# Adaptive-norm block with pooling, attention and convolution branches, gated output projection

A Trainium2 kernel in raw Bass, and a series of changes to it. Each change is traced through the code, then its result is given.

SP streams the weight loads through six `raw` slots, and `BEFORE`, `shifts` and `raws` tell it when a slot is free again. For each piece ScalarE writes a high half into the four-deep ring `wh`, VectorE writes the remainder into `wl`, and TensorE adds three products per tile into PSUM. The opening normalises and transposes `x`, builds the scale and shift of each quarter from `w_ada`, and runs the first seven chunks quarter by quarter, keeping partial sums in `part`. Later pieces feed the pooling, attention and convolution branches, the gates, the output projection with its residual, and the final norm. Orders between engines, and reads after writes within ScalarE, VectorE or Pool, are kept by explicit semaphore waits, with `chained` covering the short vector and Pool sequences.

## The inputs

The reference program's inputs, by name, type and shape:

~~~text
x: float32 [1, 256, 2048]
c: float32 [1, 2048]
norm_g: float32 [1, 2048]
w_ada: float32 [1, 2048, 6144]
b_ada: float32 [1, 6144]
w_in: float32 [1, 2048, 13824]
pool_w: float32 [1, 4, 256, 256]
pool_scale: float32 [1, 1024]
attn_sink: float32 [1, 16]
conv_dw: float32 [1, 31, 1024]
conv_dw_b: float32 [1, 1024]
conv_ln_g: float32 [1, 1024]
conv_ln_b: float32 [1, 1024]
conv_pw: float32 [1, 1024, 1024]
w_branch_pool: float32 [1, 1024, 2048]
w_branch_attn: float32 [1, 1024, 2048]
w_branch_conv: float32 [1, 1024, 2048]
w_out: float32 [1, 2048, 2048]
final_g: float32 [2048]
~~~

## The kernel

This version passes the check below. Parts that the changes do not touch are left out, as marked.

~~~python
import concourse.bass as bass
from concourse import mybir
from contextlib import ExitStack
P = 128
D_MODEL, SEQ = 2048, 256
TH = SEQ // P
KT = D_MODEL // P
COLS = 512
PK = 4
RING = 4
EPS = 1e-6
BRANCH = 1024
BT = BRANCH // P
TAPS = 31
HEADS, KV_HEADS, HEAD_DIM = 16, 4, 64
GROUP = HEADS // KV_HEADS
CHUNK = 64
WINDOWS = (2, 4, 8, 16)
PAD = 16
SLOT = TAPS - 1 + SEQ
COL_POOL_U, COL_POOL_Z, COL_Q, COL_KV, COL_ATTN_Z = 0, 1024, 2048, 3072, 3584
COL_CONV_A, COL_CONV_B, COL_CONV_Z, COL_GATES = 4608, 5632, 6656, 7680
MASKED = -1e30
V_NORM_G, V_B_ADA, V_POOL_SCALE, V_DW_B, V_LN_G, V_LN_B, V_ROWS = 0, 16, 64, 72, 80, 88, 96
CHUNKS = [("a0", 4), ("b0", 4), ("a1", 4), ("b1", 4), ("u0", 4), ("u1", 4), ("zp0", 4), ("zp1", 4),
# ... lines 26 to 30 left out
OPEN = ("a0", "b0", "a1", "b1", "u0", "u1", "zp0")
QUARTERS = 4
WIDTH = len(OPEN)
OPENING = WIDTH * QUARTERS
STAY = 2
NUM, CHUNK_OF, END = {}, {}, {}
# ... lines 37 to 41 left out
        END[_name] = _at + 1
    _m += _pieces
    if _name != "a1":
        NUM[_name] = _n
        _n += 1
M_END = _m
LOADS = [(_kind, 0, _i) for _kind in ("scale", "shift") for _i in range(4)]
for _k in range(QUARTERS):
    for _j in range(WIDTH):
        LOADS += [("weights", WIDTH * _k + _j, 0)]
        if _k + 1 < QUARTERS and 2 <= _j < 6:
            LOADS += [("shift", _k + 1, _j - 2), ("scale", _k + 1, _j - 2)]
GATE_AFTER = (112, 113, 115, 116, 118, 119, 121, 122, 124, 125, 127, 128, 130, 131, 133, 134)
# ... lines 55 to 58 left out
LOAD_OF = {load: g for g, load in enumerate(LOADS)}
RAWS = 6
SLOT_OF, BEFORE = [], []
_last = {_s: -1 for _s in range(RAWS)}
for _g in range(len(LOADS)):
# ... lines 64 to 66 left out
    _last[_s] = _g
def load_of(m):
    return LOAD_OF["weights", m, 0]
def landed(g):
    return 16 * sum(s == SLOT_OF[g] for s in SLOT_OF[:g + 1])
def shifts(g):
    return sum(load[0] == "shift" for load in LOADS[:g + 1])
def raws(g):
    return g + 1 - shifts(g)
TAPS_AT = {m: 4 for m in range(26, 88)}
QUAD = 32
def program(nc, a, out):
    F32 = mybir.dt.float32
    F32R = mybir.dt.float32r
    ALU = mybir.AluOpType
    ACT = mybir.ActivationFunctionType
    AX = mybir.AxisListType.X
    HALF = D_MODEL // 2
    base = 16512
    KB = 1024
    def at(name, shape, dt, offset):
        return nc.alloc_sbuf_tensor_at(name, shape, dt, offset=base + offset)
    act_h = at("act_h", [P, KT, SEQ], F32R, 0)
    act_l = at("act_l", [P, KT, SEQ], F32R, 16 * KB)
# ... lines 91 to 157 left out
    inv_den = small[:, 76:80]
    out_sums = small[:, 80:88]
    out_rstd = small[:, 88:90]
    out_sum = small[:, 90:92]
    x_var = small[:, 92:94]
    newton = small[:, 94:96]
    ctx = ExitStack()
    with ctx:
        def bank(name, shape):
            return ctx.enter_context(nc.psum_tensor(name, shape, F32))
        def sem(name):
            return ctx.enter_context(nc.semaphore(name))
        acc = [bank("acc_even", [P, TH, COLS]), bank("acc_odd", [P, TH, COLS])]
        pa = bank("side_a", [P, 2 * COLS])
        pb = bank("side_b", [P, 2 * COLS])
        pa_tok = pa[:, :].rearrange("p (h c) -> p h c", h=TH)
        pb_tok = pb[:, :].rearrange("p (h c) -> p h c", h=TH)
        x_loaded = [sem("x_low_loaded"), sem("x_high_loaded")]
        vec_loaded, tap_loaded = sem("vec_loaded"), sem("tap_loaded")
        c_loaded, sink_loaded, pool_w_loaded = sem("c_loaded"), sem("sink_loaded"), sem("pool_w_loaded")
        gate_b_loaded, x_res_loaded, final_loaded = sem("gate_b_loaded"), sem("x_res_loaded"), sem("final_loaded")
        stored = sem("stored")
        loaded = [sem(f"loaded_{s}") for s in range(RAWS)]
        high_done = sem("high_done")
        raw_done = sem("raw_done")
        shift_done = sem("shift_done")
        used = sem("used")
        acc_free = [sem("acc_even_free"), sem("acc_odd_free")]
        pool_chain, dve_chain = sem("pool_chain"), sem("dve_chain")
        ident_ready, consts_ready, pads_ready = sem("ident_ready"), sem("consts_ready"), sem("pads_ready")
        counts_ready = sem("counts_ready")
        vec_t, vec_ready, c_ready = sem("vec_transposed"), sem("vec_ready"), sem("c_ready")
# ... lines 190 to 227 left out
        SOURCE = {"a0": (w_in, COL_CONV_A), "a1": (w_in, COL_CONV_A + COLS), "b0": (w_in, COL_CONV_B),
# ... lines 229 to 241 left out
        def freed(name):
            return acc_free[NUM[name] % 2], NUM[name] // 2 + 1
        def sums_of(name):
            return acc[NUM[name] % 2] if name in NUM else pa_tok
        PARTS = WIDTH - STAY
        part_banks = [pa[:, 0:COLS], pa[:, COLS:2 * COLS], pb[:, COLS:2 * COLS]]
        def part_turn(m, h):
            return 2 * (PARTS * (m // WIDTH) + m % WIDTH - STAY) + h
        def scale_columns(q):
            return pb[:, 1:1 + PK] if q else pb[:, COLS:COLS + PK]
        def x_side(b):
            return acc[b % 2][:, :, :].rearrange("p h (t s) -> p (h t) s", s=SEQ)
        UNITS = 2 * KV_HEADS
        PAIRS = GROUP // 2
        def unit_pair(u):
            return u // 4
        def unit_heads(u):
            for n in range(GROUP):
                j = n // PAIRS
                yield n, j, 2 * unit_pair(u) + j, PAIRS * (u // 2 % 2) + n % PAIRS
        def score_step(u):
            return 71 + 2 * u
        @block.sync
        def _(sp):
            sp.dma_start(c_in, a["c"][0].rearrange("(p k) -> p k", k=KT)).then_inc(c_loaded, 16)
            for g, (kind, q, i) in enumerate(LOADS):
                if g == 1:
                    for h in range(TH):
                        sp.dma_start(x_tok[:, h, :], x_rows[:, h, :]).then_inc(x_loaded[h], 16)
                before = BEFORE[g]
                if before >= 0 and LOADS[before][0] == "shift":
                    sp.wait_ge(shift_done, shifts(before))
                elif before >= 0:
                    sp.wait_ge(raw_done, raws(before))
                if kind == "weights":
                    name, piece, _ = CHUNK_OF[q]
                    w, col = SOURCE[name]
                    k0 = PK * piece
                else:
                    w, k0 = w_ada, PK * i
                    col = COLS * q + {"shift": 0, "scale": D_MODEL, "gate": 2 * D_MODEL}[kind]
                first = 0
                if g == load_of(0):
                    first = PK // 2
                    sp.dma_start(raw[SLOT_OF[g]][:, 0:first, :], w[:, k0:k0 + first, col:col + COLS]
                                 ).then_inc(first_loaded, 16)
                sp.dma_start(raw[SLOT_OF[g]][:, first:PK, :], w[:, k0 + first:k0 + PK, col:col + COLS]
                             ).then_inc(loaded[SLOT_OF[g]], 16)
            for h in range(TH):
                sp.wait_ge(out_ready, h + 1)
                sp.dma_start(out_rows[:, h, 0:HALF], x_res[:, h, 0:HALF]).then_inc(stored, 16)
            sp.wait_ge(stored, 16 * 2 * TH)
        @block.gpsimd
        def _(pool):
            count = [0]
            def chained(ins):
                count[0] += 1
                ins.then_inc(pool_chain, 1)
                pool.wait_ge(pool_chain, count[0])
            chained(nc.gpsimd.memset(ident[:, :], 0.0))
            nc.gpsimd.affine_select(out=ident[:, :], in_=ident[:, :], compare_op=ALU.not_equal, fill=1.0,
                                    base=0, pattern=[[-1, P]], channel_multiplier=1).then_inc(ident_ready, 1)
            for row, name, rows in ((V_NORM_G, "norm_g", 16), (V_B_ADA, "b_ada", 48),
                                    (V_POOL_SCALE, "pool_scale", 8), (V_DW_B, "conv_dw_b", 8),
                                    (V_LN_G, "conv_ln_g", 8), (V_LN_B, "conv_ln_b", 8)):
                pool.dma_start(vec_rows[row:row + rows, :], a[name][0].rearrange("(r p) -> r p", p=P)
                               ).then_inc(vec_loaded, 16)
            tap_view = a["conv_dw"][0].rearrange("k (t c) -> (k t) c", c=P)
            for i in range(2):
                pool.dma_start(tap_rows[0:124, i, :], tap_view[124 * i:124 * (i + 1), :]).then_inc(tap_loaded, 16)
            pool.dma_start(sinks, a["attn_sink"][0, :].partition_broadcast(P)).then_inc(sink_loaded, 16)
            nc.gpsimd.iota(inv_count[:, 3, :], pattern=[[1, PAD]], base=1, channel_multiplier=0,
                           allow_small_or_imprecise_dtypes=True).then_inc(counts_ready, 1)
            nc.gpsimd.memset(ones[:, :], 1.0)
            chained(nc.gpsimd.memset(mask[:, :], 0.0))
            nc.gpsimd.memset(mask[0:CHUNK, CHUNK:P], MASKED)
            nc.gpsimd.memset(mask[0:CHUNK, P + 3 * CHUNK:P + 4 * CHUNK], MASKED)
            nc.gpsimd.memset(mask[CHUNK:P, P:P + CHUNK], MASKED).then_inc(consts_ready, 1)
            pool.wait_ge(x_t, 4)
            pool.dma_start(pool_w[:, :, :, :], a["pool_w"][0].rearrange("g (k p) n -> p g k n", p=P)
                           ).then_inc(pool_w_loaded, 16)
            pool.wait_ge(h_ready, KT)
            nc.gpsimd.memset(conv_slots[:, 2:BT + 2, 0:TAPS - 1], 0.0)
            nc.gpsimd.memset(pool_in[:, :, 0:PAD], 0.0).then_inc(pads_ready, 1)
            pool.wait_ge(used, END["pw1"])
            pool.dma_start(x_res[:, :, :], x_rows).then_inc(x_res_loaded, 16)
            pool.dma_start(final_rows[:, :], a["final_g"].partition_broadcast(P)).then_inc(final_loaded, 16)
            pool.wait_ge(y_t, 6)
            pool.dma_start(gate_rows[:, :], a["b_ada"][0, 2 * D_MODEL:3 * D_MODEL].partition_broadcast(P)
                           ).then_inc(gate_b_loaded, 16)
        @block.scalar
        def _(act):
            def split(m):
                if m < M_END:
                    g = load_of(m)
                    act.wait_ge(loaded[SLOT_OF[g]], landed(g))
                    if m >= RING:
                        act.wait_ge(used, m - RING + 1)
                    nc.scalar.activation(wh[:, m % RING], raw[SLOT_OF[g]][:, :, :], ACT.Copy).then_inc(high_done, 1)
            def evacuate(name, dst, func):
                act.wait_ge(used, END[name])
                nc.scalar.activation(dst, sums_of(name)[:, :, :], func).then_inc(acc_free[NUM[name] % 2], 1)
            def spread(dst, src, ready, count, signal):
                act.wait_ge(ready, count)
                nc.scalar.activation(dst, src, ACT.Copy).then_inc(signal, 1)
            def by_tiles(bank_):
                return bank_[:, :].rearrange("p (t s) -> p t s", t=4)
            act.wait_ge(c_loaded, 16)
            nc.scalar.activation(c_act, c_in, ACT.Silu).then_inc(c_ready, 1)
            for h in range(TH):
                act.wait_ge(x_loaded[h], 16)
                if h:
                    act.wait_ge(x_squared, h)
                nc.scalar.activation(square_out[:, :], x_tok[:, h, :], ACT.Square,
                                     accum_out=x_sum[:, h:h + 1]).then_inc(x_squared, 1)
            act.wait_ge(var_ready, 1)
            nc.scalar.activation(x_rstd, x_var, ACT.Sqrt).then_inc(root_ready, 1)
            for b in range(4):
                spread(x_chan[:, 4 * b:4 * b + 4, :], x_side(b), x_t, b + 1, x_copied)
            def copy_shift(q):
                spread(shift_rows[:, :], pb[:, 0:COLS], shift_done, 4 * (q + 1), shift_copied)
            def first_split(half):
                g = load_of(0)
                tiles = slice(PK // 2 * half, PK // 2 * (half + 1))
                if half:
                    act.wait_ge(loaded[SLOT_OF[g]], landed(g))
                else:
                    act.wait_ge(first_loaded, 16)
                nc.scalar.activation(wh[:, 0, tiles, :], raw[SLOT_OF[g]][:, tiles, :], ACT.Copy
                                     ).then_inc(high_done if half else first_high, 1)
            def modulate_tile(t):
                act.wait_ge(mod_ready, 1)
                nc.scalar.activation(act_h[:, t, :], x_chan[:, t, :], ACT.Identity, scale=mod_scale[:, t:t + 1],
                                     bias=mod_shift[:, t:t + 1]).then_inc(h_high, 1)
            def modulate(q):
                act.wait_ge(mod_ready, q + 1)
                act.wait_ge(h_ready, PK * q)
                for t in range(PK):
                    last = nc.scalar.activation(h_tmp[:, t, :], x_chan[:, PK * q + t, :], ACT.Identity,
                                                scale=mod_scale[:, t:t + 1], bias=mod_shift[:, t:t + 1])
                last.then_inc(h_full, 1)
                act.wait_ge(h_full, q)
                nc.scalar.activation(act_h[:, PK * q:PK * q + PK, :], h_tmp[:, :, :], ACT.Copy).then_inc(h_high, PK)
            def keep(m):
                act.wait_ge(used, m + 1)
                for h in range(TH):
                    nc.scalar.activation(part[CHUNK_OF[m][0]][:, h, :], part_banks[part_turn(m, h) % 3], ACT.Copy
                                         ).then_inc(part_copied, 1)
# ... lines 390 to 416 left out
            def softmax_exp(u):
                width = P * (u % 2 + 1)
                act.wait_ge(max_ready, u + 1)
                for g in range(GROUP):
                    cols = slice(g * width, (g + 1) * width)
                    nc.scalar.activation(probs[:, cols], probs[:, cols], ACT.Exp, bias=neg_max[:, g:g + 1],
                                         accum_out=denom[:, g:g + 1])
                nc.scalar.activation(sink_exp, sink_exp, ACT.Exp).then_inc(exp_done, 1)
            def copy_probs(u):
                width = COLS * (u % 2 + 1)
                act.wait_ge(probs_td, u + 1)
                nc.scalar.activation(probs_t[:, :, :].rearrange("p k c -> p (k c)")[:, 0:width],
                                     pb[:, 0:width], ACT.Copy).then_inc(probs_copied, 1)
            def take_q(i):
                name = f"q{i}"
                act.wait_ge(used, END[name])
                for h in range(TH):
                    last = nc.scalar.activation(
                        q_tok[:, h, :].rearrange("p (g k d) -> p k g d", k=2, g=GROUP),
                        sums_of(name)[:, h, :].rearrange("p (k g d) -> p k g d", k=2, g=GROUP), ACT.Copy)
                last.then_inc(acc_free[NUM[name] % 2], 1)
            def gate_sigmoid(name, buffer, merges):
                if merges:
                    act.wait_ge(merged_ready, merges)
                evacuate(name, gate_sig[buffer][:, :, :], ACT.Sigmoid)
            def square_result(j, h, ready):
                act.wait_ge(res_ready, ready)
                if j or h:
                    act.wait_ge(res_squared, TH * j + h)
                nc.scalar.activation(square_dump, x_res[:, h, bass.ts(j, COLS)], ACT.Square,
                                     accum_out=out_sums[:, 4 * h + j:4 * h + j + 1]).then_inc(res_squared, 1)
            for m in range(OPENING - WIDTH - RING + 1, M_END):
# ... lines 449 to 519 left out
                if m == 99:
                    act.wait_ge(ln_scaled, 1)
                    for t in range(BT):
                        last = nc.scalar.activation(conv_slots[:, t, 0:SEQ], conv_slots[:, t, 0:SEQ], ACT.Silu,
                                                    scale=vec[:, V_LN_G + t:V_LN_G + t + 1],
                                                    bias=vec[:, V_LN_B + t:V_LN_B + t + 1])
                    last.then_inc(ln_silu, 1)
                if m == 100:
                    act.wait_ge(ln_silu, 1)
# ... lines 529 to 540 left out
                split(m + RING)
            for h in range(TH):
                square_result(3, h, 4 + h)
                act.wait_ge(var_ready, 3 + h)
                nc.scalar.activation(out_rstd[:, h:h + 1], out_sum[:, h:h + 1], ACT.Sqrt).then_inc(root_ready, 1)
                act.wait_ge(rstd_ready, h + 1)
                half = x_res[:, h, HALF:D_MODEL]
                nc.scalar.activation(half, half, ACT.Copy, scale=out_rstd[:, h:h + 1]).then_inc(out_high, 1)
                act.wait_ge(out_high, h + 1)
                act.dma_start(out_rows[:, h, HALF:D_MODEL], half).then_inc(stored, 16)
        @block.vector
        def _(dve):
            count = [0]
            def chained(ins):
                count[0] += 1
                ins.then_inc(dve_chain, 1)
                dve.wait_ge(dve_chain, count[0])
            def split(m):
                if m < M_END:
                    dve.wait_ge(high_done, m + 1)
                    nc.vector.tensor_tensor(wl[:, m % RING], raw[SLOT_OF[load_of(m)]][:, :, :],
                                            wh[:, m % RING].bitcast(F32), ALU.subtract).then_inc(raw_done, 1)
            def low_halves(number, dst_h, dst_l, src):
                dve.wait_ge(y_high, number)
                nc.vector.tensor_tensor(dst_l, src[:, :].rearrange("p (t s) -> p t s", t=4),
                                        dst_h.bitcast(F32), ALU.subtract).then_inc(y_ready, 1)
            def inverse_root(root, var, tmp, number):
                dve.wait_ge(root_ready, number)
                chained(nc.vector.reciprocal(root, root))
                chained(nc.vector.scalar_tensor_tensor(tmp, root, -0.5, root, ALU.mult, ALU.mult))
                chained(nc.vector.tensor_tensor(tmp, tmp, var, ALU.mult))
                chained(nc.vector.scalar_tensor_tensor(root, tmp, 1.5, root, ALU.add, ALU.mult))
            def vectors():
                dve.wait_ge(vec_t, 1)
                nc.vector.tensor_copy(vec[:, :], pa[:, 0:V_ROWS])
                nc.vector.tensor_copy(taps[:, :].rearrange("p (i r) -> p i r", i=2),
                                      pa[:, 128:640].rearrange("p (i r) -> p i r", i=2)[:, :, 0:124]
                                      ).then_inc(vec_ready, 1)
                dve.wait_ge(vec_ready, 1)
                scale_b = vec[:, V_B_ADA + KT:V_B_ADA + 2 * KT]
                chained(nc.vector.tensor_scalar(scale_b, scale_b, 1.0, None, ALU.add))
            def scale_piece(q, i):
                g = LOAD_OF["scale", q, i]
                if q and i == 0:
                    dve.wait_ge(mod_t, q)
                dve.wait_ge(loaded[SLOT_OF[g]], landed(g))
                if i:
                    dve.wait_ge(raw_done, raws(LOAD_OF["scale", q, i - 1]))
                for t in range(PK):
                    src, column = raw[SLOT_OF[g]][:, t, :], c_act[:, PK * i + t:PK * i + t + 1]
                    if i == 0 and t == 0:
                        last = nc.vector.tensor_scalar(ada_sums[:, :], src, column, None, ALU.mult)
                    else:
                        last = nc.vector.scalar_tensor_tensor(ada_sums[:, :], src, column, ada_sums[:, :],
                                                              ALU.mult, ALU.add)
                    if t < PK - 1:
                        chained(last)
                last.then_inc(raw_done, 1)
            def first_split(half):
                g = load_of(0)
                tiles = slice(PK // 2 * half, PK // 2 * (half + 1))
                dve.wait_ge(high_done if half else first_high, 1)
                nc.vector.tensor_tensor(wl[:, 0, tiles, :], raw[SLOT_OF[g]][:, tiles, :],
                                        wh[:, 0, tiles, :].bitcast(F32), ALU.subtract
                                        ).then_inc(raw_done if half else first_low, 1)
            def modulation_columns(q):
                k = PK * q
                dve.wait_ge(mod_t, q + 1)
                if q:
                    dve.wait_ge(h_high, PK * q)
                chained(nc.vector.tensor_tensor(mod_scale, scale_columns(q), vec[:, V_B_ADA + KT + k:V_B_ADA + KT + k + 4],
                                                ALU.add))
                nc.vector.tensor_tensor(mod_scale, mod_scale, vec[:, V_NORM_G + k:V_NORM_G + k + 4], ALU.mult)
                groups = pb[:, 0:COLS].rearrange("p (t g r) -> p t g r", t=PK, g=PK)[:, :, :, 0]
                chained(nc.vector.tensor_reduce(mod_shift, groups, AX, ALU.add))
                nc.vector.tensor_tensor(mod_shift, mod_shift, vec[:, V_B_ADA + k:V_B_ADA + k + 4], ALU.add
                                        ).then_inc(mod_ready, 1)
            def hidden_tile(t):
                dve.wait_ge(mod_ready, 1)
                chained(nc.vector.tensor_scalar(h_tmp[:, t, :], x_chan[:, t, :], mod_scale[:, t:t + 1],
                                                mod_shift[:, t:t + 1], ALU.mult, ALU.add))
                dve.wait_ge(h_high, t + 1)
                nc.vector.tensor_tensor(act_l[:, t, :], h_tmp[:, t, :], act_h[:, t, :].bitcast(F32), ALU.subtract
                                        ).then_inc(h_ready, 1)
            def hidden_low(q):
                dve.wait_ge(h_high, PK * (q + 1))
                nc.vector.tensor_tensor(act_l[:, PK * q:PK * q + PK, :], h_tmp[:, :, :],
                                        act_h[:, PK * q:PK * q + PK, :].bitcast(F32), ALU.subtract).then_inc(h_ready, PK)
            def add_part(m):
                total = part[CHUNK_OF[m][0]]
                dve.wait_ge(used, m + 1)
                dve.wait_ge(part_copied, 2 * PARTS)
                for h in range(TH):
                    nc.vector.tensor_tensor(total[:, h, :], part_banks[part_turn(m, h) % 3], total[:, h, :], ALU.add
                                            ).then_inc(part_added, 1)
            def last_part(name):
                total = part[name][:, :, :]
                dve.wait_ge(used, END[name])
                dve.wait_ge(part_added, 4 * PARTS)
                ins = nc.vector.tensor_tensor(total, sums_of(name)[:, :, :], total, ALU.add)
                if name in NUM:
                    ins.then_inc(acc_free[NUM[name] % 2], 1)
                    dve.wait_ge(*freed(name))
                    nc.vector.engine_nop().then_inc(part_done, 1)
                else:
                    ins.then_inc(part_done, 1)
            dve.wait_ge(c_ready, 1)
            nc.vector.tensor_copy(c_wide[:, :, :], c_act.unsqueeze(2).broadcast_to([P, KT, QUAD])).then_inc(c_spread, 1)
            scale_piece(0, 0)
            dve.wait_ge(x_squared, 2)
            nc.vector.tensor_scalar(x_var, x_sum, 1.0 / D_MODEL, EPS, ALU.mult, ALU.add).then_inc(var_ready, 1)
            dve.wait_ge(var_ready, 1)
            inverse_root(x_rstd, x_var, newton, 1)
            for h in range(TH):
                last = nc.vector.tensor_scalar(x_tok[:, h, :], x_tok[:, h, :], x_rstd[:, h:h + 1], None, ALU.mult)
            last.then_inc(x_scaled, 1)
            scale_piece(0, 1)
            scale_piece(0, 2)
            scale_piece(0, 3)
            vectors()
            modulation_columns(0)
            hidden_tile(0)
            first_split(0)
            hidden_tile(1)
            first_split(1)
            hidden_tile(2)
            hidden_tile(3)
            dve.wait_ge(counts_ready, 1)
            for g in range(4):
                chained(nc.vector.tensor_scalar(inv_count[:, g, :], inv_count[:, 3, :], float(WINDOWS[g]), None, ALU.min))
            chained(nc.vector.reciprocal(inv_count[:, :, :], inv_count[:, :, :]))
            for k in range(QUARTERS - 1):
                m = WIDTH * k
                split(m + 1)
                split(m + 2)
                if k == 2:
                    add_part(m - 1)
                scale_piece(k + 1, 0)
# ... lines 679 to 736 left out
            def pool_gated(i):
                half = zs_pool[:, :, bass.ts(i, COLS)]
                dve.wait_ge(pool_mm, i + 1)
                if i:
                    dve.wait_ge(*freed("zp1"))
                else:
                    dve.wait_ge(part_silu, 2)
                nc.vector.tensor_tensor(half, (pb_tok, pa_tok)[i], pool_silu[i][:, :, :], ALU.mult
                                        ).then_inc(pool_z_used, 1)
# ... lines 746 to 768 left out
            def denominators(u):
                dve.wait_ge(exp_done, u + 1)
                chained(nc.vector.tensor_tensor(denom, denom, sink_exp, ALU.add))
                nc.vector.reciprocal(inv_den, denom).then_inc(denom_ready, 1)
            def attend(u):
                h = u % 2
                dve.wait_ge(pv_done, u + 1)
                dve.wait_ge(denom_ready, u + 1)
                dve.wait_ge(*freed(f"za{unit_pair(u)}"))
                for n, _, hkv, g in unit_heads(u):
                    z = zs_attn[:, h, bass.ts(hkv * GROUP + g, HEAD_DIM)]
                    last = nc.vector.scalar_tensor_tensor(z, pb[:, bass.ts(n, HEAD_DIM)], inv_den[:, n:n + 1], z,
                                                          ALU.mult, ALU.mult)
                last.then_inc(attn_ready, 1)
# ... lines 783 to 798 left out
            def gate_piece(q, i):
# ... lines 800 to 803 left out
                for t in range(PK):
# ... lines 805 to 807 left out
                    else:
                        if t:
                            dve.wait_ge(gate_summed, 12 * q + 3 * i + t)
                        else:
                            dve.wait_ge(raw_done, raws(LOAD_OF["gate", q, i - 1]))
                        last = nc.vector.scalar_tensor_tensor(gate_sums[:, :], src, column, gate_sums[:, :],
                                                              ALU.mult, ALU.add)
                    last.then_inc(gate_summed if t < PK - 1 else raw_done, 1)
            def residual(j):
                name, cols = f"o{j}", bass.ts(j, COLS)
                dve.wait_ge(used, END[name])
                if j:
                    dve.wait_ge(res_ready, j)
                nc.vector.tensor_tensor(out_tmp[:, :, :], sums_of(name)[:, :, :],
                                        gate_rows[:, cols].unsqueeze(1).broadcast_to([P, TH, COLS]), ALU.mult
                                        ).then_inc(acc_free[NUM[name] % 2], 1)
                dve.wait_ge(*freed(name))
                nc.vector.tensor_tensor(x_res[:, :, cols], x_res[:, :, cols], out_tmp[:, :, :], ALU.add
                                        ).then_inc(res_ready, 1)
            def scale_result(j):
                cols = bass.ts(j, COLS)
                if j == 0:
                    dve.wait_ge(final_loaded, 16)
                dve.wait_ge(res_squared, TH * (j + 1))
                nc.vector.tensor_tensor(x_res[:, :, cols], x_res[:, :, cols],
                                        final_rows[:, cols].unsqueeze(1).broadcast_to([P, TH, COLS]), ALU.mult)
            taps_done = 0
            for m in range(OPENING - WIDTH - RING + 1, M_END):
                if m == 20:
                    add_part(m)
                if m == 23:
                    dve.wait_ge(*freed("b0"))
                    nc.vector.tensor_tensor(glu_a[0][:, :, :], sums_of("a0")[:, :, :], glu_b[:, :, :], ALU.mult
                                            ).then_inc(acc_free[NUM["a0"] % 2], 1)
                if m in (24, 25, 26, 27, 28):
                    last_part(OPEN[m - 22])
                if m == 26:
                    dve.wait_ge(part_silu, 1)
                    nc.vector.tensor_tensor(glu_a[1][:, :, :], glu_a[1][:, :, :], part["b1"][:, :, :], ALU.mult
                                            ).then_inc(glu_ready, 1)
                if m in (30, 32):
                    pool_windows((m - 30) // 2)
                if m in (33, 35):
                    pool_gated((m - 33) // 2)
                if m in (36, 38):
                    b = (m - 36) // 2
                    dve.wait_ge(y_high, 1 + b)
                    for t in range(4):
                        k = 4 * b + t
                        last = nc.vector.scalar_tensor_tensor(y_l[:, k, :], (pb, pa)[b][:, bass.ts(t, SEQ)],
                                                              vec[:, V_POOL_SCALE + k:V_POOL_SCALE + k + 1],
                                                              y_h[:, k, :].bitcast(F32), ALU.mult, ALU.subtract)
                    last.then_inc(y_ready, 1)
                if m in (88, 91):
                    b = (m - 88) // 3
# ... lines 863 to 880 left out
                if m == 98:
                    dve.wait_ge(ln_sq_summed, 1)
                    nc.vector.tensor_scalar(ln_stat[:, :], pa[:, COLS:COLS + SEQ], 1.0 / BRANCH, EPS,
                                            ALU.mult, ALU.add).then_inc(var_ready, 1)
                    dve.wait_ge(var_ready, 2)
                    inverse_root(ln_rstd[:, :], ln_stat[:, :], ln_newton[:, :], 2)
# ... lines 887 to 903 left out
                if m in (116, 122, 128, 134):
                    q = (m - 116) // 6
                    dve.wait_ge(gate_rows_mm, q + 1)
                    dve.wait_ge(gate_b_loaded, 16)
                    row = gate_rows[:, bass.ts(q, COLS)]
                    nc.vector.tensor_tensor(row, row, pa[:, 0:COLS], ALU.add).then_inc(gate_added, 1)
                if m in (132, 134, 136, 138):
                    j = (m - 132) // 2
                    tiles = slice(4 * j, 4 * j + 4)
                    low_halves(7 + j, act_h[:, tiles, :], act_l[:, tiles, :], (pb, pb, pa, pb)[j])
                if m in (140, 144, 148):
                    if m == 140:
                        dve.wait_ge(gate_added, 4)
                        dve.wait_ge(x_res_loaded, 16)
# ... lines 918 to 936 left out
            for h in range(TH):
                rest = x_res[:, h, cols]
                dve.wait_ge(tile_summed, h + 1)
                chained(nc.vector.tensor_tensor(out_tmp[:, h, :], sums_of("o3")[:, h, :], gate_rows[:, cols],
                                                ALU.mult))
                nc.vector.tensor_tensor(rest, rest, out_tmp[:, h, :], ALU.add).then_inc(res_ready, 1)
                dve.wait_ge(res_squared, 3 * TH + h + 1)
                total = out_sum[:, h:h + 1]
                chained(nc.vector.tensor_reduce(total, out_sums[:, 4 * h:4 * h + 4], AX, ALU.add))
                nc.vector.tensor_scalar(total, total, 1.0 / D_MODEL, EPS, ALU.mult, ALU.add).then_inc(var_ready, 1)
                chained(nc.vector.tensor_tensor(rest, rest, final_rows[:, cols], ALU.mult))
                dve.wait_ge(var_ready, 3 + h)
                inverse_root(out_rstd[:, h:h + 1], total, newton[:, h:h + 1], 3 + h)
                nc.vector.engine_nop().then_inc(rstd_ready, 1)
                half = x_res[:, h, 0:HALF]
                nc.vector.tensor_scalar(half, half, out_rstd[:, h:h + 1], None, ALU.mult).then_inc(out_ready, 1)
        @block.tensor
        def _(pe):
            def products(lhs_h, lhs_l, k, slot, i, sums, h, begin, end):
                tokens = slice(P * h, P * (h + 1))
                xh, xl = lhs_h[:, k, tokens], lhs_l[:, k, tokens]
                nc.tensor.matmul(sums, xh, wh[:, slot, i, :], start=begin, stop=False)
                nc.tensor.matmul(sums, xh, wl[:, slot, i, :], start=False, stop=False)
                return nc.tensor.matmul(sums, xl, wh[:, slot, i, :], start=False, stop=end)
            def piece(lhs_h, lhs_l, k0, m, sums, first, last):
                pe.wait_ge(raw_done, raws(load_of(m)))
                for i in range(PK):
                    for h in range(TH):
                        ins = products(lhs_h, lhs_l, k0 + i, m % RING, i, sums[:, h, :], h,
                                       first and i == 0, last and i == PK - 1)
                ins.then_inc(used, 1)
            def first_piece(sums):
                for i in range(PK):
                    pe.wait_ge(h_ready, i + 1)
                    if i == 0:
                        pe.wait_ge(first_low, 1)
                    if i == PK // 2:
                        pe.wait_ge(raw_done, raws(load_of(0)))
                    for h in range(TH):
                        ins = products(act_h, act_l, i, 0, i, sums[:, h, :], h, i == 0, False)
                ins.then_inc(used, 1)
            def transpose4(dst, src, ready):
                for t in range(4):
                    for h in range(TH):
                        ins = nc.tensor.transpose(dst[:, SEQ * t + P * h:SEQ * t + P * (h + 1)],
                                                  src(h, t), ident[:, :])
                ins.then_inc(ready, 1)
            def block_of(buf, col=0):
                return lambda h, t: buf[:, h, col + P * t:col + P * (t + 1)]
            def shift_piece(q, i):
                g = LOAD_OF["shift", q, i]
                pe.wait_ge(loaded[SLOT_OF[g]], landed(g))
                if q and i == 0:
                    pe.wait_ge(mod_ready, q)
                for t in range(PK):
                    rows = slice(QUAD * t, QUAD * (t + 1))
                    ins = nc.tensor.matmul(pb[rows, 0:COLS], c_wide[:, PK * i + t, :], raw[SLOT_OF[g]][:, t, :],
                                           start=(i == 0), stop=(i == 3), tile_position=(0, QUAD * t))
                ins.then_inc(shift_done, 1)
            def scale_sums(q):
                pe.wait_ge(raw_done, raws(LOAD_OF["scale", q, 3]))
                pe.wait_ge(consts_ready, 1)
                for t in range(PK):
                    ins = nc.tensor.matmul(scale_columns(q)[:, t:t + 1], ada_sums[:, P * t:P * (t + 1)], ones[:, 0:1],
                                           start=True, stop=True)
                return ins
            def modulation(q):
                pe.wait_ge(shift_copied, q + 1)
                for t in range(PK):
                    ins = nc.tensor.transpose(pb[:, P * t:P * (t + 1)], shift_rows[:, P * t:P * (t + 1)], ident[:, :])
                if q:
                    ins = scale_sums(q)
                ins.then_inc(mod_t, 1)
            def halves(m):
                pe.wait_ge(raw_done, raws(load_of(m)))
                for h in range(TH):
                    turn = part_turn(m, h)
                    if 3 <= turn < 3 + 2 * PARTS:
                        pe.wait_ge(part_copied, turn - 2)
                    elif turn >= 3:
                        pe.wait_ge(part_added, turn - 2 - 2 * PARTS)
                    for i in range(PK):
                        ins = products(act_h, act_l, PK * (m // WIDTH) + i, m % RING, i, part_banks[turn % 3], h,
                                       i == 0, i == PK - 1)
                ins.then_inc(used, 1)
            def x_transposes(b):
                if b >= 2:
                    pe.wait_ge(x_copied, b - 1)
                dst = x_side(b)
                for t in range(4):
                    for h in range(TH):
                        ins = nc.tensor.transpose(dst[:, t, P * h:P * (h + 1)],
                                                  x_tok[:, h, COLS * b + P * t:COLS * b + P * (t + 1)], ident[:, :])
                ins.then_inc(x_t, 1)
            pe.wait_ge(ident_ready, 1)
            pe.wait_ge(x_scaled, 1)
# ... lines 1033 to 1038 left out
            x_transposes(3)
            pe.wait_ge(vec_loaded, 16 * 6)
            pe.wait_ge(tap_loaded, 16 * 2)
            nc.tensor.transpose(pa[:, 0:V_ROWS], vec_rows[0:V_ROWS, :], ident[0:V_ROWS, 0:V_ROWS])
            nc.tensor.transpose(pa[:, 128:252], tap_rows[0:124, 0, :], ident[0:124, 0:124])
            nc.tensor.transpose(pa[:, 384:508], tap_rows[0:124, 1, :], ident[0:124, 0:124]).then_inc(vec_t, 1)
            shift_piece(0, 2)
            scale_sums(0)
# ... lines 1047 to 1050 left out
            for k in range(QUARTERS - 1):
                if k:
                    pe.wait_ge(h_ready, PK * (k + 1))
                for j in range(WIDTH):
                    m = WIDTH * k + j
                    if m == 0:
                        first_piece(sums_of(OPEN[0]))
                    elif j < STAY:
                        piece(act_h, act_l, PK * k, m, sums_of(OPEN[j]), k == 0, False)
                    else:
                        halves(m)
                    if 1 <= j < 5:
                        shift_piece(k + 1, j - 1)
                    if j == 5:
                        modulation(k + 1)
            pe.wait_ge(h_ready, KT)
            def pool_mix(i):
                pe.wait_ge(mixed_ready, i + 1)
# ... lines 1069 to 1103 left out
            def unit_values(u):
                h = u % 2
                pe.wait_ge(probs_copied, u + 1)
                for n, _, hkv, _ in unit_heads(u):
                    for kt in range(h + 1):
                        ins = nc.tensor.matmul(pb[:, HEAD_DIM * n:HEAD_DIM * (n + 1)],
                                               probs_t[:, kt, P * n:P * (n + 1)],
                                               kv_tok[:, kt, SEQ + HEAD_DIM * hkv:SEQ + HEAD_DIM * (hkv + 1)],
                                               start=(kt == 0), stop=(kt == h))
                ins.then_inc(pv_done, 1)
            def column_sums(dst, ready):
                nc.tensor.matmul(dst, ones[:, :], ln_stat[:, :], start=True, stop=True).then_inc(ready, 1)
# ... lines 1116 to 1232 left out
_INPUTS = ["x", "c", "norm_g", "w_ada", "b_ada", "w_in", "pool_w", "pool_scale", "attn_sink", "conv_dw",
           "conv_dw_b", "conv_ln_g", "conv_ln_b", "conv_pw", "w_branch_pool", "w_branch_attn",
           "w_branch_conv", "w_out", "final_g"]
def kernel(**inputs):
# ... lines 1237 to 1241 left out
    for name in _INPUTS:
        array = np.ascontiguousarray(inputs[name])
        arrays[f"in_{name}"] = array
        args[name] = nc.dram_tensor(f"in_{name}", array.shape, mybir.dt.from_np(array.dtype),
                                    kind="ExternalInput").ap()
    out = nc.dram_tensor("out", (1, SEQ, D_MODEL), mybir.dt.float32, kind="ExternalOutput").ap()
# ... lines 1248 to 1251 left out
~~~

## The check

Each version is built for the chip and then run in the instruction-level simulator with its race detector on. The run must end, and the outputs must be finite and agree with the reference within bounds. A version can fail by a data race (a PSUM bank conflict among them), a semaphore race, a deadlock, NaN or inf, wrong values, a read of memory that it has not written, or a refusal by the build. The simulator fills memory that was never written with NaN and refuses most reads of bytes that still belong to an earlier tile.

## Change 1, to the kernel above

This one passes the check and is taken as given; some later changes start from it.

~~~diff
--- before.py
+++ after.py
@@ -81,7 +81,7 @@
     ALU = mybir.AluOpType
     ACT = mybir.ActivationFunctionType
     AX = mybir.AxisListType.X
-    HALF = D_MODEL // 2
+    SHARE = 1280
     base = 16512
     KB = 1024
     def at(name, shape, dt, offset):
@@ -289,7 +289,7 @@
                              ).then_inc(loaded[SLOT_OF[g]], 16)
             for h in range(TH):
                 sp.wait_ge(out_ready, h + 1)
-                sp.dma_start(out_rows[:, h, 0:HALF], x_res[:, h, 0:HALF]).then_inc(stored, 16)
+                sp.dma_start(out_rows[:, h, 0:SHARE], x_res[:, h, 0:SHARE]).then_inc(stored, 16)
             sp.wait_ge(stored, 16 * 2 * TH)
         @block.gpsimd
         def _(pool):
@@ -317,10 +317,9 @@
             nc.gpsimd.memset(mask[0:CHUNK, CHUNK:P], MASKED)
             nc.gpsimd.memset(mask[0:CHUNK, P + 3 * CHUNK:P + 4 * CHUNK], MASKED)
             nc.gpsimd.memset(mask[CHUNK:P, P:P + CHUNK], MASKED).then_inc(consts_ready, 1)
-            pool.wait_ge(x_t, 4)
+            pool.wait_ge(h_ready, KT)
             pool.dma_start(pool_w[:, :, :, :], a["pool_w"][0].rearrange("g (k p) n -> p g k n", p=P)
                            ).then_inc(pool_w_loaded, 16)
-            pool.wait_ge(h_ready, KT)
             nc.gpsimd.memset(conv_slots[:, 2:BT + 2, 0:TAPS - 1], 0.0)
             nc.gpsimd.memset(pool_in[:, :, 0:PAD], 0.0).then_inc(pads_ready, 1)
             pool.wait_ge(used, END["pw1"])
@@ -544,10 +543,10 @@
                 act.wait_ge(var_ready, 3 + h)
                 nc.scalar.activation(out_rstd[:, h:h + 1], out_sum[:, h:h + 1], ACT.Sqrt).then_inc(root_ready, 1)
                 act.wait_ge(rstd_ready, h + 1)
-                half = x_res[:, h, HALF:D_MODEL]
+                half = x_res[:, h, SHARE:D_MODEL]
                 nc.scalar.activation(half, half, ACT.Copy, scale=out_rstd[:, h:h + 1]).then_inc(out_high, 1)
                 act.wait_ge(out_high, h + 1)
-                act.dma_start(out_rows[:, h, HALF:D_MODEL], half).then_inc(stored, 16)
+                act.dma_start(out_rows[:, h, SHARE:D_MODEL], half).then_inc(stored, 16)
         @block.vector
         def _(dve):
             count = [0]
@@ -596,13 +595,15 @@
                     if t < PK - 1:
                         chained(last)
                 last.then_inc(raw_done, 1)
-            def first_split(half):
-                g = load_of(0)
-                tiles = slice(PK // 2 * half, PK // 2 * (half + 1))
-                dve.wait_ge(high_done if half else first_high, 1)
-                nc.vector.tensor_tensor(wl[:, 0, tiles, :], raw[SLOT_OF[g]][:, tiles, :],
-                                        wh[:, 0, tiles, :].bitcast(F32), ALU.subtract
-                                        ).then_inc(raw_done if half else first_low, 1)
+            def first_split_rest():
+                tiles = slice(PK // 2, PK)
+                dve.wait_ge(high_done, 1)
+                nc.vector.tensor_tensor(wl[:, 0, tiles, :], raw[SLOT_OF[load_of(0)]][:, tiles, :],
+                                        wh[:, 0, tiles, :].bitcast(F32), ALU.subtract).then_inc(raw_done, 1)
+            def first_split_tile(t):
+                dve.wait_ge(first_high, 1)
+                nc.vector.tensor_tensor(wl[:, 0, t, :], raw[SLOT_OF[load_of(0)]][:, t, :], wh[:, 0, t, :].bitcast(F32),
+                                        ALU.subtract).then_inc(first_low, 1)
             def modulation_columns(q):
                 k = PK * q
                 dve.wait_ge(mod_t, q + 1)
@@ -660,9 +661,10 @@
             vectors()
             modulation_columns(0)
             hidden_tile(0)
-            first_split(0)
+            first_split_tile(0)
             hidden_tile(1)
-            first_split(1)
+            first_split_tile(1)
+            first_split_rest()
             hidden_tile(2)
             hidden_tile(3)
             dve.wait_ge(counts_ready, 1)
@@ -835,12 +837,12 @@
             for m in range(OPENING - WIDTH - RING + 1, M_END):
                 if m == 20:
                     add_part(m)
-                if m == 23:
+                if m == 22:
                     dve.wait_ge(*freed("b0"))
                     nc.vector.tensor_tensor(glu_a[0][:, :, :], sums_of("a0")[:, :, :], glu_b[:, :, :], ALU.mult
                                             ).then_inc(acc_free[NUM["a0"] % 2], 1)
-                if m in (24, 25, 26, 27, 28):
-                    last_part(OPEN[m - 22])
+                if m in (23, 24, 25, 26, 27):
+                    last_part(OPEN[m - 21])
                 if m == 26:
                     dve.wait_ge(part_silu, 1)
                     nc.vector.tensor_tensor(glu_a[1][:, :, :], glu_a[1][:, :, :], part["b1"][:, :, :], ALU.mult
@@ -907,8 +909,8 @@
                     dve.wait_ge(gate_b_loaded, 16)
                     row = gate_rows[:, bass.ts(q, COLS)]
                     nc.vector.tensor_tensor(row, row, pa[:, 0:COLS], ALU.add).then_inc(gate_added, 1)
-                if m in (132, 134, 136, 138):
-                    j = (m - 132) // 2
+                if m in (131, 133, 135, 137):
+                    j = (m - 131) // 2
                     tiles = slice(4 * j, 4 * j + 4)
                     low_halves(7 + j, act_h[:, tiles, :], act_l[:, tiles, :], (pb, pb, pa, pb)[j])
                 if m in (140, 144, 148):
@@ -948,7 +950,7 @@
                 dve.wait_ge(var_ready, 3 + h)
                 inverse_root(out_rstd[:, h:h + 1], total, newton[:, h:h + 1], 3 + h)
                 nc.vector.engine_nop().then_inc(rstd_ready, 1)
-                half = x_res[:, h, 0:HALF]
+                half = x_res[:, h, 0:SHARE]
                 nc.vector.tensor_scalar(half, half, out_rstd[:, h:h + 1], None, ALU.mult).then_inc(out_ready, 1)
         @block.tensor
         def _(pe):
@@ -968,8 +970,8 @@
             def first_piece(sums):
                 for i in range(PK):
                     pe.wait_ge(h_ready, i + 1)
-                    if i == 0:
-                        pe.wait_ge(first_low, 1)
+                    if i < PK // 2:
+                        pe.wait_ge(first_low, i + 1)
                     if i == PK // 2:
                         pe.wait_ge(raw_done, raws(load_of(0)))
                     for h in range(TH):
~~~

## Change 2, on top of change 1

~~~diff
--- before.py
+++ after.py
@@ -656,21 +656,16 @@
                 last = nc.vector.tensor_scalar(x_tok[:, h, :], x_tok[:, h, :], x_rstd[:, h:h + 1], None, ALU.mult)
             last.then_inc(x_scaled, 1)
             scale_piece(0, 1)
+            vectors()
             scale_piece(0, 2)
-            scale_piece(0, 3)
-            vectors()
-            modulation_columns(0)
-            hidden_tile(0)
-            first_split_tile(0)
-            hidden_tile(1)
-            first_split_tile(1)
-            first_split_rest()
-            hidden_tile(2)
-            hidden_tile(3)
             dve.wait_ge(counts_ready, 1)
             for g in range(4):
                 chained(nc.vector.tensor_scalar(inv_count[:, g, :], inv_count[:, 3, :], float(WINDOWS[g]), None, ALU.min))
             chained(nc.vector.reciprocal(inv_count[:, :, :], inv_count[:, :, :]))
+            scale_piece(0, 3)
+            modulation_columns(0)
+            split(0)
+            hidden_low(0)
             for k in range(QUARTERS - 1):
                 m = WIDTH * k
                 split(m + 1)
@@ -837,7 +832,7 @@
             for m in range(OPENING - WIDTH - RING + 1, M_END):
                 if m == 20:
                     add_part(m)
-                if m == 22:
+                if m == 23:
                     dve.wait_ge(*freed("b0"))
                     nc.vector.tensor_tensor(glu_a[0][:, :, :], sums_of("a0")[:, :, :], glu_b[:, :, :], ALU.mult
                                             ).then_inc(acc_free[NUM["a0"] % 2], 1)
~~~

The change reorders the vector engine's opening, replaces its `hidden_tile` and first-split calls with `split(0)` and `hidden_low(0)`, and moves the `glu_a[0]` product to `m == 23`. Two things are to be checked: whether every `first_low` count that `first_piece` awaits is signalled once its `wl` tile is written, and whether `h_tmp` holds all four modulated tiles when `hidden_low(0)` reads it.

`first_piece` waits for `first_low` at 1 and at 2. `first_split_tile` is its only signaller, and both calls are gone. `split(0)` writes all of `wl[:, 0]` but increments only `raw_done`, so `first_low` stays 0. TensorE meets that wait only behind `pe.wait_ge(h_ready, i + 1)`, and `h_ready` now first rises in `hidden_low(0)`, so the vector step runs first.

`hidden_low(0)` waits for `h_high` at 4 and then reads `h_tmp[:, :, :]`. For the first quarter `modulate_tile` gives those increments, and it writes `act_h[:, t, :]` straight from `x_chan`. The writer of `h_tmp` was `hidden_tile`, which is no longer called. The other writer, `modulate(q)`, increments `h_full` once per call and waits for it at `q`, so its calls begin at 1. That call waits for `h_ready` at 4, which `hidden_low(0)` itself signals.

No element of `h_tmp` is therefore written when `hidden_low(0)` reads it. The unsignalled `first_low` is a second fault, a deadlock that lies behind this read.

Verdict: it reads memory that it has not written, or goes out of bounds.

Result: the version read memory that it had not written, or went out of bounds.

~~~text
RuntimeError: Attempt to read data for sbuf tensor h_tmp_60 (id: 17) accessed memory that's uninitialized
~~~

## Change 3, on top of change 1

~~~diff
--- before.py
+++ after.py
@@ -71,6 +71,12 @@
     return 16 * sum(s == SLOT_OF[g] for s in SLOT_OF[:g + 1])
 def shifts(g):
     return sum(load[0] == "shift" for load in LOADS[:g + 1])
+def by_pool(load):
+    return load[0] == "shift" and load[1] > 0 and load[2] < 2
+def pool_shifts(g):
+    return sum(by_pool(load) for load in LOADS[:g + 1])
+def pe_shifts(g):
+    return shifts(g) - pool_shifts(g)
 def raws(g):
     return g + 1 - shifts(g)
 TAPS_AT = {m: 4 for m in range(26, 88)}
@@ -180,7 +186,7 @@
         loaded = [sem(f"loaded_{s}") for s in range(RAWS)]
         high_done = sem("high_done")
         raw_done = sem("raw_done")
-        shift_done = sem("shift_done")
+        shift_done, pool_summed = sem("shift_done"), sem("shift_summed_by_pool")
         used = sem("used")
         acc_free = [sem("acc_even_free"), sem("acc_odd_free")]
         pool_chain, dve_chain = sem("pool_chain"), sem("dve_chain")
@@ -269,8 +275,10 @@
                     for h in range(TH):
                         sp.dma_start(x_tok[:, h, :], x_rows[:, h, :]).then_inc(x_loaded[h], 16)
                 before = BEFORE[g]
-                if before >= 0 and LOADS[before][0] == "shift":
-                    sp.wait_ge(shift_done, shifts(before))
+                if before >= 0 and by_pool(LOADS[before]):
+                    sp.wait_ge(pool_summed, pool_shifts(before))
+                elif before >= 0 and LOADS[before][0] == "shift":
+                    sp.wait_ge(shift_done, pe_shifts(before))
                 elif before >= 0:
                     sp.wait_ge(raw_done, raws(before))
                 if kind == "weights":
@@ -317,6 +325,25 @@
             nc.gpsimd.memset(mask[0:CHUNK, CHUNK:P], MASKED)
             nc.gpsimd.memset(mask[0:CHUNK, P + 3 * CHUNK:P + 4 * CHUNK], MASKED)
             nc.gpsimd.memset(mask[CHUNK:P, P:P + CHUNK], MASKED).then_inc(consts_ready, 1)
+            pool.wait_ge(consts_ready, 1)
+            pool.wait_ge(c_ready, 1)
+            for q in range(1, QUARTERS):
+                if q > 1:
+                    pool.wait_ge(mod_t, q)
+                for i in range(2):
+                    g = LOAD_OF["shift", q, i]
+                    pool.wait_ge(loaded[SLOT_OF[g]], landed(g))
+                    for t in range(PK):
+                        src, column = raw[SLOT_OF[g]][:, t, :], c_act[:, PK * i + t:PK * i + t + 1]
+                        dst = src if i or t else gate_sums[:, :]
+                        last = nc.gpsimd.tensor_tensor(dst, src, column.broadcast_to([P, COLS]), ALU.mult)
+                        if i or t:
+                            chained(last)
+                            last = nc.gpsimd.tensor_tensor(gate_sums[:, :], gate_sums[:, :], src, ALU.add)
+                        if t < PK - 1:
+                            chained(last)
+                    last.then_inc(pool_summed, 1)
+                    pool.wait_ge(pool_summed, 2 * q - 1 + i)
             pool.wait_ge(h_ready, KT)
             pool.dma_start(pool_w[:, :, :, :], a["pool_w"][0].rearrange("g (k p) n -> p g k n", p=P)
                            ).then_inc(pool_w_loaded, 16)
@@ -358,7 +385,7 @@
             for b in range(4):
                 spread(x_chan[:, 4 * b:4 * b + 4, :], x_side(b), x_t, b + 1, x_copied)
             def copy_shift(q):
-                spread(shift_rows[:, :], pb[:, 0:COLS], shift_done, 4 * (q + 1), shift_copied)
+                spread(shift_rows[:, :], pb[:, 0:COLS], shift_done, pe_shifts(LOAD_OF["shift", q, 3]), shift_copied)
             def first_split(half):
                 g = load_of(0)
                 tiles = slice(PK // 2 * half, PK // 2 * (half + 1))
@@ -614,6 +641,8 @@
                 nc.vector.tensor_tensor(mod_scale, mod_scale, vec[:, V_NORM_G + k:V_NORM_G + k + 4], ALU.mult)
                 groups = pb[:, 0:COLS].rearrange("p (t g r) -> p t g r", t=PK, g=PK)[:, :, :, 0]
                 chained(nc.vector.tensor_reduce(mod_shift, groups, AX, ALU.add))
+                if q:
+                    chained(nc.vector.tensor_tensor(mod_shift, mod_shift, pb[:, 1 + PK:1 + 2 * PK], ALU.add))
                 nc.vector.tensor_tensor(mod_shift, mod_shift, vec[:, V_B_ADA + k:V_B_ADA + k + 4], ALU.add
                                         ).then_inc(mod_ready, 1)
             def hidden_tile(t):
@@ -988,12 +1017,13 @@
             def shift_piece(q, i):
                 g = LOAD_OF["shift", q, i]
                 pe.wait_ge(loaded[SLOT_OF[g]], landed(g))
-                if q and i == 0:
+                first = 2 if q else 0
+                if q and i == first:
                     pe.wait_ge(mod_ready, q)
                 for t in range(PK):
                     rows = slice(QUAD * t, QUAD * (t + 1))
                     ins = nc.tensor.matmul(pb[rows, 0:COLS], c_wide[:, PK * i + t, :], raw[SLOT_OF[g]][:, t, :],
-                                           start=(i == 0), stop=(i == 3), tile_position=(0, QUAD * t))
+                                           start=(i == first), stop=(i == 3), tile_position=(0, QUAD * t))
                 ins.then_inc(shift_done, 1)
             def scale_sums(q):
                 pe.wait_ge(raw_done, raws(LOAD_OF["scale", q, 3]))
@@ -1007,7 +1037,11 @@
                 for t in range(PK):
                     ins = nc.tensor.transpose(pb[:, P * t:P * (t + 1)], shift_rows[:, P * t:P * (t + 1)], ident[:, :])
                 if q:
-                    ins = scale_sums(q)
+                    scale_sums(q)
+                    pe.wait_ge(pool_summed, pool_shifts(LOAD_OF["shift", q, 3]))
+                    for t in range(PK):
+                        ins = nc.tensor.matmul(pb[:, 1 + PK + t:2 + PK + t], gate_sums[:, P * t:P * (t + 1)], ones[:, 0:1],
+                                               start=True, stop=True)
                 ins.then_inc(mod_t, 1)
             def halves(m):
                 pe.wait_ge(raw_done, raws(load_of(m)))
@@ -1061,7 +1095,7 @@
                         piece(act_h, act_l, PK * k, m, sums_of(OPEN[j]), k == 0, False)
                     else:
                         halves(m)
-                    if 1 <= j < 5:
+                    if 3 <= j < 5:
                         shift_piece(k + 1, j - 1)
                     if j == 5:
                         modulation(k + 1)
~~~

The change has the Pool engine sum the first two shift pieces of each later quarter into `gate_sums`, which the tensor engine then reduces into `pb`. Two things are to be checked: whether `gate_sums` is free when Pool first writes it and stays intact until `modulation` has read it, and whether `pool_summed` and `shift_done` hold each `raw` slot until its last access.

The placement of `gate_sums` is among the lines left out; by name, its other printed user, `gate_piece`, works on gate loads placed by `GATE_AFTER` from 112 on, when VectorE is past the `mod_t` wait of `modulation_columns(3)`. Before the loop Pool awaits its memsets through `consts_ready`. Every sum instruction is then awaited through `chained` or `pool_summed`. Pool has counted 2q after quarter q, exactly what `modulation(q)` awaits. Pool starts quarter 2 or 3 only after `mod_t` reaches q, and that increment sits on the last matmul reading `gate_sums`. Its results take columns 5 to 8 of `pb`, beside the scales in 1 to 4; `groups` reads only multiples of 32.

Pool's last add of a piece is its last access to the `raw` slot and carries `pool_summed`. SP awaits `pool_shifts(before)`, 2(q - 1) + i + 1, the same count. TensorE keeps pieces 2 and 3, so `shift_done` reaches 2q + 3 and 2q + 4, equal to `pe_shifts`; `copy_shift` awaits the latter. Piece 2 now starts the accumulation behind `mod_ready`. Pool's `mod_t` wait needs only earlier loads, so no circle forms.

Verdict: it passes the check.

Result: the version passed the check.

## Change 4, to the kernel above

~~~diff
--- before.py
+++ after.py
@@ -172,8 +172,7 @@
         pb = bank("side_b", [P, 2 * COLS])
         pa_tok = pa[:, :].rearrange("p (h c) -> p h c", h=TH)
         pb_tok = pb[:, :].rearrange("p (h c) -> p h c", h=TH)
-        x_loaded = [sem("x_low_loaded"), sem("x_high_loaded")]
-        vec_loaded, tap_loaded = sem("vec_loaded"), sem("tap_loaded")
+        x_loaded, vec_loaded, tap_loaded = sem("x_loaded"), sem("vec_loaded"), sem("tap_loaded")
         c_loaded, sink_loaded, pool_w_loaded = sem("c_loaded"), sem("sink_loaded"), sem("pool_w_loaded")
         gate_b_loaded, x_res_loaded, final_loaded = sem("gate_b_loaded"), sem("x_res_loaded"), sem("final_loaded")
         stored = sem("stored")
@@ -267,7 +266,7 @@
             for g, (kind, q, i) in enumerate(LOADS):
                 if g == 1:
                     for h in range(TH):
-                        sp.dma_start(x_tok[:, h, :], x_rows[:, h, :]).then_inc(x_loaded[h], 16)
+                        sp.dma_start(x_tok[:, h, :], x_rows[:, h, :]).then_inc(x_loaded, 16)
                 before = BEFORE[g]
                 if before >= 0 and LOADS[before][0] == "shift":
                     sp.wait_ge(shift_done, shifts(before))
@@ -349,7 +348,7 @@
             act.wait_ge(c_loaded, 16)
             nc.scalar.activation(c_act, c_in, ACT.Silu).then_inc(c_ready, 1)
             for h in range(TH):
-                act.wait_ge(x_loaded[h], 16)
+                act.wait_ge(x_loaded, 16 * (h + 1))
                 if h:
                     act.wait_ge(x_squared, h)
                 nc.scalar.activation(square_out[:, :], x_tok[:, h, :], ACT.Square,
@@ -616,7 +615,6 @@
                 nc.vector.tensor_tensor(mod_shift, mod_shift, vec[:, V_B_ADA + k:V_B_ADA + k + 4], ALU.add
                                         ).then_inc(mod_ready, 1)
             def hidden_tile(t):
-                dve.wait_ge(mod_ready, 1)
                 chained(nc.vector.tensor_scalar(h_tmp[:, t, :], x_chan[:, t, :], mod_scale[:, t:t + 1],
                                                 mod_shift[:, t:t + 1], ALU.mult, ALU.add))
                 dve.wait_ge(h_high, t + 1)
~~~

The change replaces the two `x_loaded` semaphores with one that both halves of the `x_tok` load increment, and drops the `mod_ready` wait from `hidden_tile`. Two things are to be checked: whether `x_loaded` at 16 proves that the first half of `x_tok` has landed, and whether the last write of `mod_shift` is complete before `hidden_tile(0)` reads it.

At `g == 1` SP issues both `x_tok` loads back to back with no wait between them, and each now adds 16 to `x_loaded`. ScalarE waits for 16 and then squares `x_tok[:, 0, :]`. The Trainium skill's page "DMA: Bandwidth & Descriptors" says that a DMA's 16 is made of increments from SDMA engines that finish independently, and that two DMAs in flight on one semaphore let the later one's completions fill the earlier one's count. Eight increments from each load, for example, make 16 while part of the first half is missing. The wait for 16 can be met by either load and proves neither, so it is a semaphore race. The wait for 32 needs both loads in full and is sound.

The last write of `mod_shift` in `modulation_columns(0)` carries only `.then_inc(mod_ready, 1)`, and the next vector instruction, in `hidden_tile(0)`, reads `mod_shift` with no wait left between them. That is a second fault, a data race. It is met later, because VectorE gets there only past `dve.wait_ge(x_squared, 2)`, which is signalled by the squares behind the `x_loaded` waits.

Verdict: it fails with a semaphore race.

Result: the version failed with a semaphore race.

~~~text
SemaphoreRace: Activation (I-558) waits for semaphore $100 x_loaded >= 16, which can be met by SP (I-119) (incremented it to 16) and also by SP (I-120) (incremented it to 32): on hardware the wait may pass after either.
~~~
